# A change to a kernel

A Trainium2 kernel in raw Bass. Each change is traced through the code before it is run; then its result is given, and at the end why.

## The inputs

From the reference program:

~~~python
D_MODEL = 1024
BATCH = 1
SEQ = 256
DEPTH = 2
CHUNK = 64
EPS = 1e-6
CONV_CH = D_MODEL // 2
CONV_WIDTH = 31
GLA_HEADS = 4
GLA_DK = D_MODEL // 16
GLA_DV = D_MODEL // 8
GLA_GATE_RANK = 16
GLA_GATE_TAU = 16.0
FOX_HEADS = 16
FOX_HD = D_MODEL // FOX_HEADS
Q_BLOCK = 128
PEER_HEADS = 8
PEER_NKEYS = 128
PEER_N = PEER_NKEYS * PEER_NKEYS
PEER_QDIM = 256
PEER_TOPK = 16
PEER_TOKEN_BLOCK = 128
EVEN_IN = 2 * CONV_CH + 2 * GLA_HEADS * GLA_DK + 2 * GLA_HEADS * GLA_DV + GLA_GATE_RANK
ODD_IN = 3 * FOX_HEADS * FOX_HD + FOX_HEADS
DEPTH_2 = 1
HEAD_DIM = 64
NSA_HEADS = 8
NSA_KV_HEADS = 2
NSA_GROUP = NSA_HEADS // NSA_KV_HEADS
SB_HEADS = 8
CMP_BLOCK = 32
CMP_STRIDE = 16
CMP_HIDDEN = HEAD_DIM
SEL_BLOCK = 64
SEL_TOPK = 16
WINDOW = 512
NSA_QBLOCK = 64
SB_QBLOCK = 128
N_BUCKETS = 32
MAX_DISTANCE = 128
D_FF = 4 * D_MODEL
FORCED_BONUS = 1e4
NEG_BLOCK = -1e9
NEG_LOGIT = -1e30
Q_A_W = NSA_HEADS * HEAD_DIM
KV_A_W = NSA_KV_HEADS * HEAD_DIM
GATE_A_W = NSA_HEADS * 3
def setup_inputs(seed=0):
    out = dict(first_inputs(seed))
    for name, value in second_inputs(seed + 1).items():
        if name != "x":
            out[name + "_2"] = value
    return out
def setup_inputs(seed=0):
    import zlib
    import numpy as np
    out = dict(_drawn_inputs(seed))
    spreads = {}
    factors = {'ev_conv_ln_b': 5.232,
     'ev_gate_b': 3.277,
     'od_q_norm_g': 4.989,
     'od_k_norm_g': 5.228,
     'ffn_norm': 4.26,
     'rel_bias_2': 4.926,
     'norm1_g_2': 8.0,
     'norm2_g_2': 7.97,
     'cmp_pos_2': 3.343,
     'cmp_k_w1_2': 5.302,
     'cmp_k_w2_2': 5.366,
     'q_norm_g_2': 8.0,
     'k_norm_g_2': 8.0}
    for name, (base, spread) in spreads.items():
        noise = np.random.default_rng([zlib.crc32(name.encode()), seed]).standard_normal(out[name].shape)
        drawn = base * np.exp(spread * noise) if base else spread * noise
        out[name] = jnp.asarray(drawn.astype(out[name].dtype))
    for name, factor in factors.items():
        out[name] = (out[name] * factor).astype(out[name].dtype)
    return out
~~~

## The kernel

This version passes the check below. Parts that the changes do not touch are left out, as marked.

~~~python
from contextlib import ExitStack
import numpy as np
import concourse.bass as bass
import concourse.mybir as mybir
F32 = mybir.dt.float32
F32R = mybir.dt.float32r
U32 = mybir.dt.uint32
ALU = mybir.AluOpType
ACT = mybir.ActivationFunctionType
AX = mybir.AxisListType.X
T = 256
D = 1024
# ... lines 13 to 38 left out
NCST = _n
# ... lines 40 to 46 left out
NCOL = _n
# ... lines 48 to 89 left out
for _sem, _events in (
# ... lines 91 to 93 left out
        ("cmp_ac", "cmpS kc_sq kc_ln kc_r Lexp PcT"),
        ("cmp_ve", "blk hid hrep kc kc_v kcn lcS Lc Pc"),
# ... lines 96 to 103 left out
        on = TOLD_ON.get(name, name)
        assert self.giver.setdefault(on, giver) == giver, (name, giver)
        if on not in self.sem:
# ... lines 107 to 113 left out
class Done:
    def __init__(self, eng, ins, step):
        self.eng, self.ins, self.step = eng, ins, step
    def then_inc(self, name, *key):
        said = self.eng.marks.count(self.eng.name, name, key, self.step)
        if self.ins is not None:
            self.ins.then_inc(self.eng.marks.of(name), self.step)
        return said
class Engine:
    def __init__(self, name, marks, e):
        self.name, self.marks, self.e, self.seen, self.table = name, marks, e, {}, None
    def wait_ge(self, name, *key):
        if self.e is None:
            return
        sem, v = self.marks.of(name), self.marks.value[(name, *key)]
        if self.seen.get(sem.name, 0) < v:
            self.seen[sem.name] = v
            self.e.wait_ge(sem, v)
    def did(self, ins):
        return Done(self, ins, 1)
    def matmul(self, out, lhsT, rhs, start, stop, skip=False):
        return self.did(self.e and self.e.matmul(out, lhsT, rhs, start=start, stop=stop, skip_group_check=skip))
    def transpose(self, out, in_, identity):
        return self.did(self.e and self.e.transpose(out, in_, identity))
    def activation(self, out, in_, func, **kw):
        need = TABLE.get(func)
        if need and need != self.table:
            self.table = need
            if need == LNEXP and self.e:
                self.e.preload_act_table_set(need)
        return self.did(self.e and self.e.activation(out, in_, func, **kw))
# ... lines 145 to 149 left out
    def tensor_tensor(self, out, a, b, op):
        return self.did(self.e and self.e.tensor_tensor(out, a, b, op))
    def tensor_scalar(self, out, a, s1, op0, s2=None, op1=None):
        if op1 is None:
            return self.did(self.e and self.e.tensor_scalar(out, a, s1, None, op0))
        return self.did(self.e and self.e.tensor_scalar(out, a, s1, s2, op0, op1))
    def scalar_tensor_tensor(self, out, a, s, b, op0, op1):
        return self.did(self.e and self.e.scalar_tensor_tensor(out=out, in0=a, scalar=s, in1=b, op0=op0, op1=op1))
# ... lines 158 to 175 left out
    def dma_start(self, out, in_):
        return Done(self, self.e and self.e.dma_start(out, in_), 16)
LNEXP = "natural_log_exp_and_others"
TABLE = {ACT.Exp: LNEXP, ACT.Ln: LNEXP, ACT.Gelu: "gelu", ACT.Silu: "silu_and_others", ACT.Sigmoid: "sigmoid"}
MUL, ADD, SUB, MAX, MIN, EQ = ALU.mult, ALU.add, ALU.subtract, ALU.max, ALU.min, ALU.is_equal
COPY = ACT.Copy
class Piece:
    def __init__(self, g, name, at, width, slot, before):
        self.g, self.name, self.at, self.width, self.slot, self.before = g, name, at, width, slot, before
# ... lines 185 to 190 left out
def flat(pieces):
    at, out = 0, []
    for w in pieces:
        out.append((at, w))
        at += 128 * w
# ... lines 196 to 198 left out
WEIGHTS = {
    "ev_in": widths(EV_RANGES, 8), "ev_out": widths(FULL, 8), "od_in": widths(OD_RANGES, 8),
    "od_out": widths(FULL, 8), "wq0": widths(WQ_RANGES, 8), "wq1": widths(WQ_RANGES, 8),
    "ada": widths(ADA_RANGES, 8), "in2": widths(IN_RANGES, 8),
# ... lines 203 to 205 left out
def declare(nc, arrays):
    io = {}
    for name, a in arrays.items():
        io[name] = nc.dram_tensor(f"in_{name}", a.shape, F32, kind="ExternalInput").ap()
# ... lines 210 to 215 stand in the diff
    with ExitStack() as ctx:
        build(nc, io, ctx)
def build(nc, io, ctx):
    marks = Marks(nc, ctx)
    sb = lambda name, n: ctx.enter_context(nc.sbuf_tensor(name, [128, n], F32))
# ... lines 221 to 223 left out
    hTf = sb("hT", 2048)
# ... lines 225 to 229 left out
    xTf, cst, col, small = sb("xT", 2048), sb("cst", NCST), sb("col", NCOL), sb("small", 1024)
    gtmp = sb("gtmp", 512).rearrange("p (n t) -> p n t", n=2)
    PS = ctx.enter_context(nc.psum_tensor("PS", [128, 8, 512], F32))
    def in_f32r(name, lo, n):
        return nc.alloc_sbuf_tensor_at(f"r_{name}", [128, n], F32R, offset=mem_at + 4 * (A + lo))
# ... lines 235 to 242 left out
    xT, hT = chunks(xTf[:, :], 8), chunks(hTf[:, :], 8)
    def C(name, rows=128):
        lo, hi = CST[name]
        return cst[0:rows, lo:hi]
    def P(name, i=None):
        lo, hi = COL[name]
# ... lines 249 to 255 stand in the diff
    ring = {"n": 0, "holds": [None] * NW}
    def piece(name, p):
        at, w = flat(WEIGHTS[name])[p]
        slot = ring["n"] % NW
        ring["n"] += 1
        pieces.append(Piece(len(pieces), name, at, w, slot, ring["holds"][slot]))
# ... lines 262 to 289 left out
    def load(sp, x):
        if x.before:
            sp.wait_ge(*done(x.before))
        src = io[x.name][x.at:x.at + 128 * x.width].rearrange("(p f) -> p f", p=128)
        sp.dma_start(wring[x.slot][:, 0:x.width], src).then_inc(f"w{x.slot}", x.g)
    def hi(ac, n):
# ... lines 296 to 298 left out
        ac.activation(sh(n), parts[n].raw, COPY).then_inc("hi", n)
# ... lines 300 to 302 left out
    emptied = [None] * 8
    def mm_T(pe, n, out, s, start=True, stop=True, after_norm=None, after=None, k0=0):
# ... lines 305 to 307 left out
        for k in range(a):
            if after_norm is not None:
# ... lines 310 to 313 left out
            if after_norm is not None:
# ... lines 315 to 326 left out
        emptied[b] = evicted
    def block_R(pe, ns, banks, evicted):
        for _ in parts_R(pe, ns, banks, evicted):
            pass
    def parts_R(pe, ns, banks, evicted):
        for u, n in enumerate(ns):
# ... lines 333 to 335 left out
            for t in range(2):
                if u == 0 and emptied[banks[t]]:
                    pe.wait_ge(*emptied[banks[t]])
                out, toks = PS[:, banks[t], 0:parts[n].b], slice(128 * t, 128 * t + 128)
# ... lines 340 to 351 left out
    def square(ac, k, c, into=None):
        ac.wait_ge(*x_ready(k, c))
        ac.activation((hT if into is None else into)[:, c, :], xT[:, c, :], ACT.Square).then_inc("sq", k, c)
    def square_sum(pe, k, c, of=None):
# ... lines 356 to 358 left out
        last = pe.matmul(PS[:, 0, 0:256], ones, (hT if of is None else of)[:, c, :], c == 0, c == 7)
# ... lines 360 to 362 left out
    def norm_ac(ac, k, shift=None):
# ... lines 364 to 366 left out
        ac.activation(rr_, rr_, ACT.Exp, scale=-0.5).then_inc("rr", k)
        for c in range(8):
            ac.wait_ge("hP" if c % 4 == 3 else "h", k, c)
            if shift is None or c % 4 == 3:
                ac.activation(hhiv[:, c, :], hT[:, c, :], COPY).then_inc("hhi", k, c)
            else:
                ac.activation(hhiv[:, c, :], hT[:, c, :], ACT.Identity, bias=shift(c)).then_inc("hhi", k, c)
    def norm_ve(ve, k, n, gain, shift=None):
        lo(ve, n)
        ve.wait_ge("rr", k)
        def low(c):
# ... lines 378 to 380 left out
            else:
                ve.scalar_tensor_tensor(hlov[:, c, :], hT[:, c, :], shift(c), hhiv[:, c, :].bitcast(F32), ADD, SUB).then_inc("hlo", k, c)
# ... lines 383 to 388 left out
    def norm_po(po, k, gain, shift=None):
        po.wait_ge("rr", k)
        for c in (3, 7):
# ... lines 392 to 395 left out
            else:
                po.tensor_scalar(h, h, gain(c), MUL, shift(c), ADD).then_inc("hP", k, c)
# ... lines 398 to 427 left out
        emptied[b] = evicted
# ... lines 429 to 432 left out
        ac.activation(rr_, rr_, ACT.Exp, scale=-0.5).then_inc("rr", k)
# ... lines 434 to 439 left out
        emptied[b] = ("rrT", k)
    def turned_scale(ac, k, b):
        ac.wait_ge("rrTp", k)
        ac.activation(rrT, PS[:, b, 0:2], COPY).then_inc("rrT", k)
# ... lines 444 to 464 left out
    def bank_wait(pe, b):
        if emptied[b]:
            pe.wait_ge(*emptied[b])
# ... lines 468 to 486 left out
    gatef, rTf, yf, qkf, of, o2 = (take(1024) for _ in range(6))
# ... lines 488 to 522 left out
    def even_po(po):
# ... lines 524 to 537 left out
        for i, (c, w) in enumerate(TAPPED):
# ... lines 539 to 543 left out
            po.tensor_tensor(y[:, c, :], y[:, c, :] if w > 1 else tapped[(i - 1) % 8], tapped[i % 8], ADD).then_inc("convP", c, w)
    def even_ac(ac):
        ac.dma_start(col[:, :], io["cols"]).then_inc("col", 0)
        ac.dma_start(cst[:, 0:256], io["cst"][:, 0:256]).then_inc("one", 0)
# ... lines 548 to 576 left out
        ac.activation(w1, w1, ACT.Ln, bias=onet).then_inc("softplus", 0)
# ... lines 578 to 614 left out
        for c in range(2):
            for t in range(2):
                ac.wait_ge("kdT", c, t)
                ac.activation(kdrow[:, t, 128 * c:128 * c + 128], PS[:, 2 + 2 * c + t, 0:128], COPY).then_inc("kdrow", c, t)
# ... lines 619 to 635 left out
        ac.activation(rTf, rTf, ACT.Silu).then_inc("silu_r", 0)
        ac.wait_ge("col", 0)
        ac.activation(cs, P("c"), ACT.Silu).then_inc("cs", 0)
# ... lines 639 to 648 left out
        ac.activation(o2, o2, ACT.Exp, scale=-0.5).then_inc("orr", 0)
        for _ in product:
            pass
        ac.wait_ge("yb", 0)
        ac.activation(hhi[:, 1024:2048], yTf[:, 1024:2048], COPY).then_inc("yhi", 1)
# ... lines 654 to 659 left out
        ac.activation(mean, PS[:, 7, 0:256], COPY, scale=1.0 / 512).then_inc("meanS", 0)
# ... lines 661 to 665 left out
        ac.activation(mean, mean, ACT.Exp, scale=-0.5).then_inc("rstd", 0)
# ... lines 667 to 669 left out
        def silu(c):
            return ac.activation(yT[:, c, :], y[:, c, :], ACT.Silu, scale=P("lng", c), bias=P("lnb", c)).then_inc("actC")
        def convolved_high(c, of_silu):
            ac.wait_ge(*of_silu)
            ac.activation(hhiv[:, c, :], yT[:, c, :], COPY).then_inc("ya_hi", c)
# ... lines 675 to 693 left out
    def even_ve(ve):
# ... lines 695 to 735 left out
        def merge(i):
# ... lines 737 to 739 left out
            for half in range(2):
                rows = slice(64 * half, 64 * half + 64)
# ... lines 742 to 800 left out
        def taps():
            odd_sum = gate[:, 0, :]
            tap = lambda w: up[:, 2, w:w + 256]
            last = [ve.tensor_scalar(y[:, 2, :], tap(0), P("cw", 2), MUL, P("cb", 2), ADD).then_inc("dveC"), None]
# ... lines 805 to 807 left out
            for w in range(2, 31):
                into = odd_sum if w % 2 else y[:, 2, :]
                ve.wait_ge(*last[w % 2])
                last[w % 2] = ve.scalar_tensor_tensor(into, tap(w), P("cw", 4 * w + 2), into, MUL, ADD).then_inc("dveC")
                yield
            ve.wait_ge(*last[0])
            ve.tensor_tensor(y[:, 2, :], y[:, 2, :], odd_sum, ADD).then_inc("convV", 2)
# ... lines 815 to 850 left out
        for _ in tap:
# ... lines 852 to 881 left out
    def residual_out(ve, c):
        ve.wait_ge("wdone", EV_OUT[8 + c])
        ve.tensor_tensor(xT[:, c, :], PS[:, c, 0:256], xT[:, c, :], ADD).then_inc("x", 0, c)
    def even_pe(pe):
# ... lines 886 to 888 left out
        def levels(i):
# ... lines 890 to 898 left out
            for par in range(2):
                rows = slice(64 * par, 64 * par + 64)
# ... lines 901 to 933 left out
        for u, _ in enumerate(parts_R(pe, EV_IN[13:17], (6, 7), ("out", 16))):
# ... lines 935 to 939 left out
        for c in range(2):
            for t in range(2):
                b = 2 + 2 * c + t
                bank_wait(pe, b)
                pe.transpose(PS[:, b, 0:128], kd[:, 256 * c + 128 * t:256 * c + 128 * t + 128], ident).then_inc("kdT", c, t)
# ... lines 945 to 948 left out
        for n in range(3):
            rows, b = slice(64 * (n % 2), 64 * (n % 2) + 64), (6, 7, 2)[n]
# ... lines 951 to 959 left out
        for par in range(2):
            if par:
                gate_r(20)
            rows, b = slice(64 * par, 64 * par + 64), 4 + par
# ... lines 964 to 1049 left out
    def peer(layer):
# ... lines 1051 to 1057 left out
        tiles, ada = [], {}
# ... lines 1059 to 1068 left out
        for j in range(128):
            if j < 127:
                V.append(table("v", j + 1))
            if layer == 0 and 4 <= j < 124 and (j - 4) % 2 == 0 and (j - 4) % 10 < 8:
                pc, q = (j - 4) // 10, (j - 4) % 10 // 2
                at, w = flat(WEIGHTS["ada"])[pc]
                i = raw_tile(io["ada"][at:at + 128 * w].rearrange("(p f) -> p f", p=128)[:, 1024 * q:1024 * q + 1024])
                tiles[i].append(("ada", pc, q))
                ada[pc, q] = i
# ... lines 1078 to 1083 left out
        def peer_sp(sp):
# ... lines 1085 to 1090 left out
            sp.dma_start(keysb, io[f"keys{layer}"].rearrange("(p f) -> p f", p=128)).then_inc("keys", layer)
# ... lines 1092 to 1094 left out
            sp.dma_start(io["xs"], xTf[:, :]).then_inc("x_out", layer)
            for i, (src, freed, _) in enumerate(tiles):
                if i == 140:
                    sp.wait_ge("prod", layer, 63)
                    sp.wait_ge("x_out", layer)
                    sp.dma_start(xTf[:, :], io["xs"]).then_inc("x_in", layer)
# ... lines 1101 to 1116 left out
        def peer_ac(ac):
            qs = [n for p in WQ for n in p]
            for i, n in enumerate(qs):
# ... lines 1120 to 1125 left out
                ac.activation(qTb[p % 2][:, j, :], PS[:, (i + 1) % 4, 0:256], COPY).then_inc("q", layer, p, j)
# ... lines 1127 to 1130 left out
                if 1 <= i < 9:
                    c = (*OWN, 3, 7)[i - 1]
                    ac.wait_ge("hP" if c % 4 == 3 else "h", k, c)
                    ac.activation(hhiv[:, c, :], hT[:, c, :], COPY).then_inc("hhi", k, c)
# ... lines 1135 to 1138 left out
            for j in range(128):
# ... lines 1140 to 1143 left out
                if j in (C_FROM - 1, C_FROM):
                    t = j - C_FROM + 1
                    ac.wait_ge("eTp", layer, t)
                    w = slice(128 * t, 128 * t + 128)
                    for i in range(3):
                        ac.activation(eT[i][:, w], PS[:, 4 + t, 128 * i:128 * i + 128], COPY)
                    for i in range(2):
                        d = ac.activation(eT[3 + i][:, w], PS[:, 4 + t, 128 * i:128 * i + 128], COPY, scale=-1.0)
# ... lines 1152 to 1156 left out
                for g in GROUPS[j - 1] if j else []:
                    ac.wait_ge("prod", layer, g)
                    ac.activation(av[:, j:128, 4 * g:4 * g + 4], PS[:, 4 + g % 4, :].rearrange("p (t j) -> p j t", t=4)[:, j:128, :],
                                  COPY).then_inc("placed", layer, g)
# ... lines 1161 to 1177 left out
                    d = ac.activation(av[:, j, n:256], PS[:, j % 4, n:256], ACT.Gelu)
                d.then_inc("gelu", layer, j)
            ac.ready(LNEXP)
            for j in range(128):
# ... lines 1182 to 1187 stand in the diff
                ac.activation(mixed[:, i, :], PS[:, 4 + i, :], COPY).then_inc("rows_a", layer, i)
            for c in range(8):
                if layer == 0:
                    gained_hi(ac, 2, c, hhiv, lambda c: P("od_g", c))
# ... lines 1192 to 1207 left out
        def coef_high(ac, j):
# ... lines 1209 to 1216 left out
            ac.activation(CH[j % 3][:, :], av[:, j, :], COPY).then_inc("c_hi", layer, j)
# ... lines 1218 to 1231 left out
        def choices(ve):
            g, s = GT.rearrange("p (h k) -> p h k", h=16), SC.rearrange("p (h k) -> p h k", h=16)
            for t in range(2):
# ... lines 1235 to 1242 left out
                for dst, src in ((cand, v16), (ecand, f16)):
                    off = 0
                    for i0, i1, n in ((0, 1, 16), (1, 2, 8), (2, 3, 5), (3, 4, 4), (4, 5, 3), (5, 8, 2), (8, 16, 1)):
# ... lines 1246 to 1249 left out
                        d = ve.tensor_tensor(dv, x, z, ADD)
# ... lines 1251 to 1268 left out
                for h in range(8):
# ... lines 1270 to 1278 left out
                    d = ve.tensor_reduce(EF[:, 128 * t + 16 * h:128 * t + 16 * h + 16], hv, ADD).then_inc("dveC")
# ... lines 1280 to 1288 left out
            ve.wait_ge(*ve.tensor_reduce(st[:, 0:16], g, ADD).then_inc("dveC"))
# ... lines 1290 to 1293 left out
        def peer_ve(ve):
# ... lines 1295 to 1321 left out
            for j in range(128):
                lo(ve, (U + V)[j + 1])
                while spent * (C_FROM - 3) < COST * (j + 1):
                    did = next(pick, None)
                    if did is None:
# ... lines 1327 to 1355 left out
            for c in range(8):
                ve.wait_ge("turned", layer, c)
                ve.tensor_tensor(xT[:, c, :], PS[:, c, 0:256], xT[:, c, :], ADD).then_inc("x", k, c)
# ... lines 1359 to 1362 left out
        def modulation_ve(ve, j):
            pc, i = (j - 4) // 10, (j - 4) % 10
            if j < 4 or pc >= 12 or i % 2:
                return
            q = i // 2
            if q < 4:
# ... lines 1369 to 1398 stand in the diff
                pe.wait_ge("keys", layer)
                for t in range(2):
                    b = 4 + 2 * (p % 2) + t
                    bank_wait(pe, b)
# ... lines 1403 to 1419 left out
            for j in range(128):
                if j in (C_FROM - 2, C_FROM - 1):
                    t = j - C_FROM + 2
                    w, b = slice(128 * t, 128 * t + 128), 4 + t
# ... lines 1424 to 1426 left out
                    for i, m in enumerate((E1, E2, GT)):
                        last = pe.transpose(PS[:, b, 128 * i:128 * i + 128], m[:, w], ident)
# ... lines 1429 to 1469 left out
            for c in range(8):
# ... lines 1471 to 1478 left out
                for t in range(2):
                    last = pe.transpose(PS[:, c, 128 * t:128 * t + 128], mixed[:, 2 * q + t, 128 * (c % 4):128 * (c % 4) + 128], ident)
# ... lines 1481 to 1488 left out
    def soft_pe_b(pe, st, i, L, pn):
# ... lines 1490 to 1492 left out
        pe.transpose(PS[:, b, 0:128], L[i % 3][:, 256:384], ident)
        pe.transpose(PS[:, b, 128:256], L[i % 3][:, 0:128], ident)
        pe.transpose(PS[:, b, 256:384], L[i % 3][:, 128:256], ident).then_inc("probT", st, i)
        emptied[b] = ("pt", st, i)
# ... lines 1497 to 1501 left out
    def soft_ac_b(ac, st, i, PT):
# ... lines 1503 to 1505 left out
        ac.activation(PT[i % 2], PS[:, 2 + i % 2, 0:384], COPY).then_inc("pt", st, i)
    def soft_ve_a(ve, st, i, L, sm, bias):
# ... lines 1508 to 1511 left out
        ve.wait_ge(*ve.tensor_tensor(l, PS[:, i % 2, 0:384], bias, ADD).then_inc("biased", st, i))
        ve.tensor_reduce(s[:, 0:1], l[:, 0:256], MAX, negate=True)
        ve.tensor_reduce(s[:, 1:2], l[:, 256:384], MAX, negate=True).then_inc("rowmax", st, i)
    def soft_ve_b(ve, st, i, L, sm, mult=None):
# ... lines 1516 to 1518 left out
        if mult is not None:
# ... lines 1520 to 1524 left out
    def odd():
# ... lines 1526 to 1531 left out
        for p, _ in order:
# ... lines 1533 to 1549 left out
        sqk, rk, sq, r = (take(1024) for _ in range(4))
        L = [take(384) for _ in range(3)]
        PT = [take(384) for _ in range(2)]
        sm = [take(8) for _ in range(3)]
# ... lines 1554 to 1567 left out
        def planned(i, slot):
            return PLAN[i][slot] if slot < len(PLAN.get(i, ())) else None
        def odd_sp(sp):
            for p, _ in order:
# ... lines 1572 to 1577 stand in the diff
            for m in range(8):
                po.wait_ge("out", MORE[m])
                w = (q if m < 4 else k_)[:, 4 + m % 4, :]
                po.tensor_tensor(w, w, rr_, MUL).then_inc("scaled_more", m)
        def out_ac(ac, dst, n, b):
            ac.wait_ge("wdone", n)
            ac.activation(dst, PS[:, b, 0:256], COPY).then_inc("out", n)
# ... lines 1585 to 1602 left out
        def between_ac(ac, m):
# ... lines 1604 to 1609 left out
            elif m is not None:
                if m < 8:
                    out_ac(ac, (q if m < 4 else k_)[:, 4 + m % 4, :], MORE[m], 6 + m % 2)
                elif m == 11:
                    v_ac(ac, MORE[m], (6, 7), 1)
                hi(ac, MORE[m + 2])
        def odd_ac(ac):
            ns = MAIN + MORE
            hi(ac, ns[1])
            scale_ac(ac, 2)
            for i, n in enumerate(MAIN):
                if i == 12:
                    v_ac(ac, n, (3, 4), 0)
                hi(ac, ns[i + 2])
                if i == 3:
                    turned_scale(ac, 2, 7)
# ... lines 1626 to 1642 left out
            for i in range(19):
# ... lines 1644 to 1652 left out
                if i >= 3 and (i - 3) % 2:
                    h = i - 3
                    ac.wait_ge("pv", "od", h)
                    ac.activation(oT[:, h // 2, :], PS[:, 4 + (h // 2) % 2, 0:256], COPY).then_inc("oT", h // 2)
                between_ac(ac, planned(i, 1))
                for c in SPLIT.get(i, ()):
                    ac.wait_ge("oT", c)
                    ac.wait_ge("wdone", NV2[3])
                    ac.activation(hhiv[:, c, :], oT[:, c, :], COPY).then_inc("ohi", c)
# ... lines 1662 to 1680 left out
        def half_add(ve, n):
            ve.wait_ge("wdone", OUT[0][n])
            ve.tensor_tensor(xT[:, n, :], PS[:, 6 + n % 2, 0:256], xT[:, n, :], ADD).then_inc("xh", n)
        def odd_ve(ve):
            ve.wait_ge("x", 1, 7)
            ve.tensor_scalar(qg, P("qg", 0), 0.125, MUL).then_inc("qg", 0)
            ve.tensor_tensor(two[:, :], ident[:, 0:16], ident[:, 32:48], ADD).then_inc("two", 0)
# ... lines 1688 to 1695 left out
            for i, n in enumerate(MAIN + MORE[0:2]):
# ... lines 1697 to 1700 left out
                if i == 7:
# ... lines 1702 to 1704 left out
                    ve.wait_ge(*ve.tensor_tensor_scan(z16, C("ones", 16)[:, 0:1].broadcast_to([16, 256]), f2[0:16, :], 0.0, MUL, ADD).then_inc("dveC"))
# ... lines 1706 to 1756 left out
        def odd_pe(pe):
# ... lines 1758 to 1787 left out
            for i in range(19):
                if i < 16:
                    h, b = i, i % 2
                    rows, c = slice(64 * (h % 2), 64 * (h % 2) + 64), h // 2
# ... lines 1792 to 1796 left out
                    pe.matmul(t0, q[rows, c, 0:128], k_[rows, c, 0:128], False, True, skip=True).then_inc("logits", "od", i)
# ... lines 1798 to 1823 left out
    def residual_add(ve, k, ns, c, gate=None):
        ve.wait_ge("wdone", ns[c])
        if gate is None:
            ve.tensor_tensor(xT[:, c, :], PS[:, c, 0:256], xT[:, c, :], ADD).then_inc("x", k, c)
        else:
            ve.scalar_tensor_tensor(xT[:, c, :], PS[:, c, 0:256], gate(c), xT[:, c, :], MUL, ADD).then_inc("x", k, c)
    def last():
# ... lines 1831 to 1882 left out
        L = [take(384) for _ in range(3)]
        PT = [take(384) for _ in range(2)]
        sm = [take(8) for _ in range(3)]
        Fv = L[0]
        blk = osbf[:, 0:960].rearrange("p (a i c) -> p a i c", a=2, i=32)
        hid15 = PT[0][:, 0:256]
# ... lines 1889 to 1909 left out
        hidr, hidl = ([in_f32r(f"h{w}{u}", at + 2048 * u, 2048) for u in range(3)] + [last_]
                      for w, at, last_ in (("h", 1024, hhi), ("l", 7168, hlo)))
        hidden = [(arena[:, 7168:13312] if i < 24 else hTf)[:, 256 * (i % 24):256 * (i % 24) + 256] for i in range(32)]
        wideh, widel = (chunks(in_f32r(f"wide{w}", at, 2112)[:, :], 8) for w, at in (("h", 14912), ("l", 17024)))
# ... lines 1914 to 1917 left out
        def last_sp(sp):
# ... lines 1919 to 1921 left out
            sp.dma_start(io["fd"].rearrange("(h n) -> h n", h=8), Fv[0:8, :]).then_inc("fd_w", 0)
            sp.wait_ge("fd_w", 0)
            sp.dma_start(ma_f.rearrange("p (h n) -> p h n", h=8),
                         bass.AP(io["fd_t"], 0, [[1, 128], [384, 8], [1, 256]])).then_inc("fd_r", 0)
# ... lines 1926 to 1934 left out
        def last_po(po):
            po.wait_ge("gs", 2)
            norm_po(po, 4, lambda c: gs1[:, c:c + 1], lambda c: mod[:, c:c + 1])
            for j in range(7):
                po.wait_ge("up_n", j)
                po.wait_ge("up_s", j)
                po.tensor_tensor(hT[:, j, :], ma[:, j, :], mb[:, j, :], ADD).then_inc("mix", j)
                po.wait_ge("mixhi", j)
                po.tensor_tensor(hlov[:, j, :], hT[:, j, :], hhiv[:, j, :].bitcast(F32), SUB).then_inc("mixlo", j)
        def fill_ac(ac):
            for i, n in enumerate(FILL):
# ... lines 1946 to 1948 left out
                if i < 4:
                    ac.activation(qb[:, i, :], PS[:, b, 0:256], COPY, scale=0.125).then_inc("out", n)
                elif i < 8:
                    ac.activation(kb[:, i - 4, :], PS[:, b, 0:256], COPY).then_inc("out", n)
                elif i == 11:
                    for t in range(2):
                        ac.activation(vb[:, t, :], PS[:, 6 + t, :], COPY).then_inc("out", n, t)
                elif 12 <= i < 20:
                    ac.wait_ge("flip", 3)
                    ac.activation(ma[:, i - 12, :], PS[:, b, 0:256], COPY).then_inc("out", n)
                elif i >= 20:
                    ac.activation(mb[:, i - 20, :], PS[:, b, 0:256], COPY).then_inc("out", n)
                hi(ac, NEXT[i + 2])
                yield
            for c in range(4):
                ac.wait_ge("onsa", c)
                ac.activation(kvr[:, 256 * c:256 * c + 256], onsa[:, c, :], COPY).then_inc("onhi", c)
                yield
        def last_ac(ac):
            ac.wait_ge("bias_mm", 0)
            ac.activation(Fv[0:8, :], PS[0:8, 6, 0:384], COPY).then_inc("bias", 0)
            norm_ac(ac, 4, lambda c: mod[:, c:c + 1])
            ns = FIRST + FILL
            hi(ac, ns[1])
            for i, n in enumerate(FIRST):
                if i < 8:
                    ac.wait_ge("wdone", n)
                    ac.activation(kvT[:, i, :] if i < 4 else qa[:, i - 4, :], PS[:, FIRST_BANK[i], 0:256], COPY).then_inc("out", n)
                elif i == 11:
                    ac.wait_ge("wdone", n)
                    for t in range(2):
                        ac.activation(vnsa[:, t, :], PS[:, 4 + t, 0:256], COPY)
# ... lines 1981 to 1992 left out
                elif i == 9:
                    for m in (0, 512):
                        ac.wait_ge("hn_ss", "qa", m)
                        ac.activation(rq[:, m:m + 512], PS[:, m // 512, :], ACT.Ln, scale=1.0 / 64, bias=epst).then_inc("hn_ln", "qa", m)
                    ac.wait_ge("hn_ln", "qa", 512)
                    ac.activation(rq, rq, ACT.Exp, scale=-0.5).then_inc("hn_r", "qa")
# ... lines 1999 to 2005 stand in the diff
                if i < 16:
                    soft_ac_a(ac, "ns", i, L, sm)
                next(fill)
                if 2 <= i < 18:
                    soft_ac_b(ac, "ns", i - 2, PT)
                if i >= 3 and items[i - 3][1:] == (1, 1):
                    c = items[i - 3][0]
                    ac.wait_ge("nsa", c)
                    ac.activation(onsa[:, c, :], PS[:, 4 + c % 2, 0:256], COPY).then_inc("onsa", c)
# ... lines 2015 to 2023 left out
                elif i == 5:
                    ac.wait_ge("PcTp", 0)
                    for hk in range(2):
                        ac.activation(PcT[:, hk, :, :].rearrange("p t n -> p (t n)"), PS[:, 5, 256 * hk:256 * hk + 256], COPY).then_inc("PcT", hk)
            for i in range(11):
# ... lines 2029 to 2043 left out
                if i == 9:
                    for _ in fill:
                        pass
                if i >= 3 and (i - 3) % 2:
                    c = (i - 3) // 2
                    ac.wait_ge("sb", i - 3)
                    ac.wait_ge(*ac.activation(osb[:, c, :], PS[:, 4 + c % 2, 0:256], COPY).then_inc("osb", c))
                    ac.activation(qar[:, 256 * c:256 * c + 256], osb[:, c, :], COPY).then_inc("oshi", c)
            def sigmoid(half, of, name):
                w = slice(1024 * half, 1024 * half + 1024)
                ac.wait_ge("out", (NA, NB)[name == "sig_b"][4 * half + 3])
                ac.activation(of[:, w], of[:, w], ACT.Sigmoid).then_inc(name, half)
            def mix_high(j):
                ac.wait_ge(*(("mix", j) if j < 7 else ("mix_last", 0)))
                ac.activation(hhiv[:, j, :], hT[:, j, :], COPY).then_inc("mixhi", j)
# ... lines 2059 to 2079 left out
            def hidden_high(i):
                ac.wait_ge("hid2", i)
                ac.activation(hidr[i // 8][:, 256 * (i % 8):256 * (i % 8) + 256], hidden[i], COPY).then_inc("hidhi", i)
# ... lines 2083 to 2099 left out
                ve.wait_ge("onhi", c)
                ve.tensor_tensor(onr[:, 256 * c:256 * c + 256], onsa[:, c, :], kvr[:, 256 * c:256 * c + 256].bitcast(F32), SUB).then_inc("onlo", c)
                yield
        def last_ve(ve):
# ... lines 2104 to 2110 stand in the diff
            ve.wait_ge("gs", 2)
            norm_ve(ve, 4, N1[0], lambda c: gs1[:, c:c + 1], lambda c: mod[:, c:c + 1])
            ve.wait_ge(*ve.memset(hid, 0.0).then_inc("dveC"))
            ve.wait_ge(*ve.memset(hrep, 0.0).then_inc("dveC"))
            ve.wait_ge(*ve.memset(vblk, 0.0).then_inc("dveC"))
            def blocks(a):
                ve.wait_ge("out", N1[a])
                kview = kvT[:, a, :].rearrange("p (c j) -> p j c", j=16)
                for half in range(2):
                    d = ve.tensor_tensor(blk[:, a, 16 * half:16 * half + 16, :], kview[:, :, half:half + 15],
                                         pos[:, 16 * half:16 * half + 16].rearrange("p (i o) -> p i o", o=1).broadcast_to([128, 16, 15]), ADD)
                d.then_inc("blk", a)
# ... lines 2123 to 2163 left out
            def gates():
                gaf = ga.rearrange("p t n -> p (t n)")
                ve.wait_ge("out", N2[3], 1)
                ve.wait_ge(*ve.tensor_scalar(gaf, gaf, 1.0, ADD).then_inc("dveC"))
                ve.wait_ge(*ve.reciprocal(gaf, gaf).then_inc("dveC"))
            def compressed(i):
# ... lines 2170 to 2173 left out
                elif i == 1:
                    for g in range(4):
                        rows = slice(32 * g, 32 * g + 32)
                        d = ve.tensor_copy(vblk[rows, :, g, :], PS[rows, 5, 64:192].rearrange("p (k d) -> p k d", k=2))
# ... lines 2178 to 2181 left out
                elif i == 3:
                    ve.wait_ge("lc", 0)
                    for hk in range(2):
                        d = ve.tensor_tensor(Lc[:, hk, :, :, 0:15].rearrange("p t g c -> p (t g) c"),
                                             PS[:, 5, 256 + 128 * hk:384 + 128 * hk].rearrange("p (n c) -> p n c", c=16)[:, :, 0:15],
                                             BC[:, hk, :, :, 0:15].rearrange("p t g c -> p (t g) c"), ADD).then_inc("lcS", hk)
# ... lines 2188 to 2190 left out
                elif i == 4:
# ... lines 2192 to 2197 left out
                    ve.wait_ge(*ve.tensor_reduce(cm[:, 0:16], L3, ADD).then_inc("dveC"))
# ... lines 2199 to 2218 left out
            for i in range(11):
                if i < 8:
                    ve.wait_ge("log1p", i)
                    ve.scalar_tensor_tensor(A1[i % 3], PS[:, i % 4, 0:384], 0.0, A1[i % 3], MAX, ADD).then_inc("softz", i)
# ... lines 2223 to 2225 left out
            for _ in fill:
# ... lines 2227 to 2241 left out
            ve.tensor_tensor(hT[:, 7, :], ma[:, 7, :], mb[:, 7, :], ADD).then_inc("mix_last", 0)
# ... lines 2243 to 2246 left out
            shift = mod[:, 24:32].rearrange("p (c o) -> p c o", o=1)
# ... lines 2248 to 2251 left out
            for c in range(1, 8):
                residual_add(ve, 4, OUT2, c - 1, lambda c: mod[:, 16 + c:17 + c])
# ... lines 2254 to 2258 left out
            residual_add(ve, 4, OUT2, 7, lambda c: mod[:, 16 + c:17 + c])
            for c in (6, 7):
                gained_lo(ve, 5, c, widel[:, :, 0:256], wideh[:, :, 0:256], g2)
            def hidden_low(i):
                r = slice(256 * (i % 8), 256 * (i % 8) + 256)
# ... lines 2264 to 2280 left out
            for c, ns in enumerate(W2):
# ... lines 2282 to 2284 left out
                if c:
                    residual_add(ve, 5, ends, c - 1, lambda c: mod[:, 40 + c:41 + c])
            residual_add(ve, 5, ends, 7, lambda c: mod[:, 40 + c:41 + c])
        def fill_pe(pe):
            for i, n in enumerate(NQB + NKB):
                block_T(pe, n, 6 + i % 2, ("out", n))
                yield
            yield from parts_R(pe, NVB, (6, 7), ("out", NVB[3]))
            for i, n in enumerate(NA + NB):
# ... lines 2294 to 2299 stand in the diff
            emptied[6] = ("bias", 0)
            def flip(p):
                pe.wait_ge("fd_r", 0)
                bank_wait(pe, 6 + p % 2)
                pe.matmul(PS[:, 6 + p % 2, :], C("flip"), ma_f[:, 512 * p:512 * p + 512], True, True).then_inc("flip", p)
                emptied[6 + p % 2] = ("B", p)
# ... lines 2306 to 2318 stand in the diff
                    flip(i - 4)
                if i == 5:
                    pe.wait_ge("hn_sq", "k12")
                    bank_wait(pe, 2)
                    pe.matmul(PS[:, 2, :], C("bd64"), sq[:, 1024:1536], True, True).then_inc("hn_ss", "k12", 0)
                    emptied[2] = ("hn_ln", "k12", 0)
            compress(0)
            for u, _ in enumerate(parts_R(pe, N2, (4, 5), ("out", N2[3]))):
# ... lines 2327 to 2329 left out
            for a in range(2):
                bank_wait(pe, a)
                pe.wait_ge("cmpS", a)
                pe.matmul(PS[:, a, 0:15], hid15[0:15, 128 * a:128 * a + 128], ident[0:15, 0:15], True, True).then_inc("hidT", a)
                emptied[a] = ("hid", a)
            fill = fill_pe(pe)
            def compressed(i):
                if i == 0:
                    pe.wait_ge("hrep", 0)
                    bank_wait(pe, 5)
                    for hk in range(2):
                        rows = slice(64 * hk, 64 * hk + 64)
                        pe.matmul(PS[rows, 5, 0:15], P("kw2")[rows, :], hid[rows, 0:15], True, True)
                        m = pe.matmul(PS[:, 5, 64 + 64 * hk:128 + 64 * hk], hrep[rows, :], P("vw2")[rows, :], True, True)
# ... lines 2344 to 2352 left out
                elif i == 2:
                    pe.wait_ge("kcn", 0)
                    bank_wait(pe, 5)
                    for hk in range(2):
                        rows = slice(64 * hk, 64 * hk + 64)
                        for t in range(2):
                            for g in range(4):
                                n = 256 + 128 * hk + 64 * t + 16 * g
                                m = pe.matmul(PS[:, 5, n:n + 15], qa[rows, g, 128 * t:128 * t + 128], kcT[rows, 0:15], True, True)
# ... lines 2362 to 2365 left out
                elif i == 5:
                    pe.wait_ge("Pc", 0)
                    bank_wait(pe, 5)
                    for hk in range(2):
                        for t in range(2):
                            m = pe.transpose(PS[:, 5, 256 * hk + 128 * t:256 * hk + 128 * t + 128], Pc[:, hk, t, :, :].rearrange("p g c -> p (g c)"), ident)
# ... lines 2372 to 2375 left out
            for i in range(19):
                if i < 16:
                    c, hk, br = items[i]
                    rows, b = slice(64 * hk, 64 * hk + 64), i % 2
                    bank_wait(pe, b)
                    pe.matmul(PS[:, b, 0:256], qa[rows, c, 128:256], kvT[rows, 2 + br, :], True, True, skip=True)
                    pe.matmul(PS[:, b, 256:384], qa[rows, c, 0:128], kvT[rows, 2 + br, 0:128], False, True, skip=True).then_inc("logits", "ns", i)
# ... lines 2383 to 2386 left out
                if i >= 3:
# ... lines 2388 to 2393 left out
                    at = 128 * br + 64 * hk
                    pe.matmul(out, vnsa[:, 0, at:at + 64], p[:, 0:256], br == 0, False, skip=True)
                    m = pe.matmul(out[:, 128:256], vnsa[:, 1, at:at + 64], p[:, 256:384], False, False, skip=True)
                    m.then_inc("pv", "ns", i - 3)
                    if (br, hk) == (1, 1):
                        pe.wait_ge("PcT", 1)
                        for kv in range(2):
                            rows = PS[64 * kv:64 * kv + 64, b, 0:256]
                            for t in range(2):
                                m = pe.matmul(rows[:, 128 * t:128 * t + 128], vblk[:, kv, c, :], PcT[:, kv, t, :], False, t == 1, skip=True)
# ... lines 2404 to 2406 left out
            for i in range(11):
                if i < 8:
                    rows, c, b = slice(64 * (i % 2), 64 * (i % 2) + 64), i // 2, i % 4
# ... lines 2410 to 2412 left out
                    pe.matmul(ps[:, 0:256], kb[rows, c, 0:128], qb[rows, c, :], True, False, skip=True)
                    pe.matmul(ps[:, 256:384], kb[rows, c, 128:256], qb[rows, c, 128:256], False, False, skip=True)
                    pe.matmul(ps[:, 0:128], ident, C("sbm"), False, False, skip=True)
                    pe.matmul(ps[:, 256:384], ident, C("sbm"), False, False, skip=True).then_inc("z", i)
# ... lines 2417 to 2485 left out
    def sync(sp):
        for i in range(4):
            sp.dma_start(xTf[:, 512 * i:512 * i + 512], io["xT"][:, 512 * i:512 * i + 512]).then_inc(f"x{i}", 0)
        load(sp, pieces[0])
        load(sp, pieces[1])
        sp.dma_start(gw2, io["gw2"]).then_inc("gw2", 0)
        sp.dma_start(small[0:32, 512:520], io["rel"]).then_inc("rel", 0)
        sp.wait_ge(f"w{pieces[1].slot}", pieces[1].g)
        load(sp, pieces[2])
        sp.dma_start(cst[:, 256:], io["cst"][:, 256:]).then_inc("cst", 0)
        for s in stages:
            s[0](sp)
        for c in range(8):
            sp.wait_ge("x", 5, c)
            sp.dma_start(io["out"][:, 256 * c:256 * c + 256], xT[:, c, :]).then_inc("stored", c)
# ... lines 2501 to 2516 left out
    programs = (("sp", sync), ("po", gpsimd), ("ac", scalar), ("ve", vector), ("pe", tensor))
# ... lines 2518 to 2598 left out
~~~

## The check

Each version is built for the chip and then run in the instruction-level simulator with its race detector on. The run must end, and the outputs must be finite and agree with the reference within bounds. A version can fail by a data race, a semaphore race, a deadlock, NaN or inf, wrong values, a read of memory that it has not written, or a refusal by the build. The simulator fills memory that was never written with NaN and refuses most reads of bytes that still belong to an earlier tile.

## Change 1, to the kernel above

~~~diff
--- before.py
+++ after.py
@@ -210,6 +210,8 @@
     io["out"] = nc.dram_tensor("out_0", (128, 8 * T), F32, kind="ExternalOutput").ap()
     io["fd_t"] = nc.dram_tensor("fd", (8 * 384,), F32, kind="Internal")
     io["fd"] = io["fd_t"].ap()
+    io["md_t"] = nc.dram_tensor("md", (12 * 512,), F32, kind="Internal")
+    io["md"] = io["md_t"].ap()
     io["xs"] = nc.dram_tensor("xs", (128, 2048), F32, kind="Internal").ap()
     return io
 def program(nc, io):
@@ -249,7 +251,8 @@
         return col[:, lo:hi] if i is None else col[:, lo + i:lo + i + 1]
     ident, ones = C("ident"), C("ones")
     gw2, rr_ = small[0:16, 0:256], small[:, 256:512]
-    ada_sum = small[:, 0:512]
+    ada_sum = [hTf[:, 512 * i:512 * i + 512] for i in range(4)]
+    ada_row, ada_in = small[:, 0:512], small[0:48, 640:768]
     tbl, epst, onet = small[0:33, 512:520], small[:, 520:521], small[:, 521:522]
     cs, mod = small[:, 528:536], small[:, 536:584]
     pieces, parts, uses = [], [], {}
@@ -1182,6 +1185,8 @@
                 if j < 127:
                     coef_high(ac, j + 1)
                     hi(ac, V[j + 1])
+                if j:
+                    modulation_ac(ac, j - 1)
             hi(ac, V[127] + 1)
             for i in (0, 2):
                 ac.wait_ge("mixed", layer, i)
@@ -1369,30 +1374,45 @@
                 n = ada[pc, q]
                 r_ = raw[n % 4]
                 ve.wait_ge(f"raw{n % 4}", layer, n)
+                s = ada_sum[pc % 4]
                 if q == 0:
                     ve.wait_ge("cs", 0)
-                    if pc:
-                        ve.wait_ge("ada_sum", pc - 1)
-                    d = ve.tensor_scalar(ada_sum, r_[:, 0:512], cs[:, 0:1], MUL)
+                    if pc >= 4:
+                        ve.wait_ge("ada_rows", pc // 4 - 1)
+                    d = ve.tensor_scalar(s, r_[:, 0:512], cs[:, 0:1], MUL)
                 else:
                     ve.wait_ge("ada", pc, q - 1)
-                    d = ve.scalar_tensor_tensor(ada_sum, r_[:, 0:512], cs[:, 2 * q:2 * q + 1], ada_sum, MUL, ADD)
+                    d = ve.scalar_tensor_tensor(s, r_[:, 0:512], cs[:, 2 * q:2 * q + 1], s, MUL, ADD)
                 ve.wait_ge(*d.then_inc("dveC"))
-                ve.scalar_tensor_tensor(ada_sum, r_[:, 512:1024], cs[:, 2 * q + 1:2 * q + 2], ada_sum, MUL, ADD).then_inc("ada", pc, q)
-            else:
-                ve.wait_ge("ada_sum", pc)
-                ve.tensor_tensor(mod[:, 4 * pc:4 * pc + 4], PS[:, pc % 4, 0:4], P("adab")[:, 4 * pc:4 * pc + 4], ADD).then_inc("mod", pc)
+                ve.scalar_tensor_tensor(s, r_[:, 512:1024], cs[:, 2 * q + 1:2 * q + 2], s, MUL, ADD).then_inc("ada", pc, q)
+        def four_pieces(j):
+            pc = (j - 4) // 10
+            if layer or j < 4 or pc >= 12 or pc % 4 != 3 or (j - 4) % 10 != 8:
+                return None
+            return pc // 4
         def modulation_pe(pe, j):
-            pc = (j - 4) // 10
-            if layer or j < 4 or pc >= 12 or (j - 4) % 10 != 8:
+            g = four_pieces(j)
+            if g is None:
                 return
-            b = pc % 4
-            bank_wait(pe, b)
-            pe.wait_ge("ada", pc, 3)
+            bank_wait(pe, g)
+            pe.wait_ge("ada", 4 * g + 3, 3)
             for m in range(4):
-                last = pe.matmul(PS[:, b, m:m + 1], ada_sum[:, 128 * m:128 * m + 128], ones[:, 0:1], True, True)
-            last.then_inc("ada_sum", pc)
-            emptied[b] = ("mod", pc)
+                last = pe.matmul(PS[32 * m:32 * m + 1, g, :], ones[:, 0:1], ada_sum[m], True, True)
+            last.then_inc("ada_rows", g)
+            emptied[g] = ("ada_row", g, 3)
+        def modulation_ac(ac, j):
+            g = four_pieces(j)
+            if g is None:
+                return
+            ac.wait_ge("ada_rows", g)
+            if g:
+                ac.wait_ge("ada_out", g - 1, 3)
+            for m in range(4):
+                d = ac.activation(ada_row[32 * m:32 * m + 1, :], PS[32 * m:32 * m + 1, g, :], COPY).then_inc("ada_row", g, m)
+            ac.wait_ge(*d)
+            for m in range(4):
+                at = 512 * (4 * g + m)
+                ac.dma_start(io["md"][at:at + 512].rearrange("(o n) -> o n", o=1), ada_row[32 * m:32 * m + 1, :]).then_inc("ada_out", g, m)
         def peer_pe(pe):
             def score(p):
                 pe.wait_ge("q", layer, p, 3)
@@ -1572,6 +1592,8 @@
                 load(sp, uses["od_in", p])
             for p in range(2):
                 load(sp, uses["od_out", p])
+            sp.wait_ge("ada_out", 2, 3)
+            sp.dma_start(ada_in, io["md"].rearrange("(m n) -> m n", n=128)).then_inc("ada_in", 0)
         def odd_po(po):
             po.wait_ge("x", 1, 0)
             po.memset(cz[:, :].bitcast(F32), 0.0).then_inc("zero", "cz")
@@ -1999,7 +2021,8 @@
                     ac.ready(TABLE[ACT.Silu])
                     for a in range(2):
                         ac.wait_ge("cmp", a)
-                        ac.activation(hid15[0:15, 128 * a:128 * a + 128], PS[0:15, 3 - a, 0:128], ACT.Silu).then_inc("cmpS", a)
+                        ac.activation(hid15[0:15, 128 * a:128 * a + 64], PS[0:15, 3 - a, 0:64], ACT.Silu)
+                        ac.activation(hid15[0:15, 128 * a + 64:128 * a + 128], PS[0:15, 6 + a, 0:64], ACT.Silu).then_inc("cmpS", a)
                     ac.ready(LNEXP)
             fill = fill_ac(ac)
             for i in range(19):
@@ -2104,7 +2127,8 @@
             ve.wait_ge("rel", 0)
             ve.wait_ge("cst", 0)
             ve.tensor_copy(tbl[32:33, :], C("negrow", 33)[32:33, :]).then_inc("tbl", 0)
-            ve.wait_ge("mod", 11)
+            ve.wait_ge("ada_turned", 0)
+            ve.wait_ge(*ve.tensor_tensor(mod, PS[:, 7, 0:48], P("adab"), ADD).then_inc("mod", 0))
             ve.scalar_tensor_tensor(gs1, mod[:, 8:16], 1.0, P("n1"), ADD, MUL).then_inc("gs", 1)
             ve.scalar_tensor_tensor(gs2, mod[:, 32:40], 1.0, P("n2"), ADD, MUL).then_inc("gs", 2)
             ve.tensor_scalar(qg, P("q2", 0), 0.125, MUL).then_inc("qg", 1)
@@ -2294,6 +2318,10 @@
                 block_T(pe, n, 6 + i % 2, ("out", n))
                 yield
         def last_pe(pe):
+            bank_wait(pe, 7)
+            pe.wait_ge("ada_in", 0)
+            pe.transpose(PS[:, 7, 0:48], ada_in, ident[0:48, 0:48]).then_inc("ada_turned", 0)
+            emptied[7] = ("mod", 0)
             bank_wait(pe, 6)
             pe.wait_ge("tbl", 0)
             pe.matmul(PS[0:8, 6, 0:384], tbl, C("hot", 33), True, True).then_inc("bias_mm", 0)
@@ -2306,13 +2334,17 @@
             def compress(a):
                 x = uses["cw1", a]
                 wi = wring[x.slot][:, 0:x.width].rearrange("p (i n) -> p i n", i=32)
-                bank_wait(pe, 3 - a)
+                heads = ((slice(0, 64), 3 - a), (slice(64, 128), 6 + a))
+                for _, b in heads:
+                    bank_wait(pe, b)
                 pe.wait_ge(f"w{x.slot}", x.g)
                 pe.wait_ge("blk", a)
                 for i in range(32):
-                    m = pe.matmul(PS[0:15, 3 - a, 0:128], blk[:, a, i, :], wi[:, i, :], i == 0, i == 31)
+                    for rows, b in heads:
+                        m = pe.matmul(PS[0:15, b, 0:64], blk[rows, a, i, :], wi[rows, i, rows], i == 0, i == 31)
                 m.then_inc("cmp", a)
-                emptied[3 - a] = ("cmpS", a)
+                for _, b in heads:
+                    emptied[b] = ("cmpS", a)
             for i, n in enumerate(N1 + N0):
                 block_T(pe, n, FIRST_BANK[i], ("out", n), after_norm=None if i else 4)
                 if i >= 4:
~~~

### Trace

1. The diff, hunk by hunk.
- Adds an internal DRAM tensor `md` of 12*512 floats.
- `ada_sum` becomes four views `hTf[:, 512*i:512*i+512]`. `ada_row = small[:, 0:512]` and `ada_in = small[0:48, 640:768]` are new.
- The ACT coefficient loop gains `modulation_ac(ac, j - 1)` for j ≥ 1.
- `modulation_ve` uses `ada_sum[pc % 4]` and drops the per-piece `mod` addition. `modulation_pe` runs for g = 0, 1, 2 only, into bank g, partitions 0/32/64/96. `modulation_ac` copies four rows into `ada_row` and issues four DMAs on `ada_out`.
- `odd_sp` waits for `ada_out` and loads `ada_in`.
- The compressed MLP's Silu is split over banks 3-a and 6+a.
- `last_ve` waits for `ada_turned` and adds `adab` to 48 columns at once.
- `last_pe` adds a transpose into bank 7.
- `compress` is split into two K=64 halves.

2. When do the pieces run? `four_pieces(j)` needs (j-4)//10 = 3, 7 or 11 and (j-4)%10 = 8, so j = 42, 82, 122. ACT serves them at its own j = 43, 83, 123, after `coef_high(ac, j + 1)` and `hi(ac, V[j + 1])`. PE at j = 42 therefore already has its coefficient for 43. For group 0, ACT waits there for `ada_rows`, which follows `ada` (3, 3), and then for its own copies. No cycle appears here.

3. Is the accumulator reused safely? Piece 0 fills view 0 and piece 3 fills view 3. The PE wait on `("ada", 3, 3)` is on DVE's last step, so its count covers pieces 0 to 2. Piece 4 reuses view 0 after `ve.wait_ge("ada_rows", 0)`, raised on the last of four matmuls. TensorE matmuls complete in program order, so all four reads have ended. This closes.

4. Are the matmuls right? `lhsT = ones[:, 0:1]` is [128,1], `rhs` is [128,512], and the output is [1,512], exactly one bank. The Trainium skill's PSUM page says that a starting matmul clears bits over the bank on only the quadrants it writes. The four outputs lie in quadrants 0 to 3, and each is a single-step group. Values are the partition sums wanted.

5. Does `hTf` still hold something live in peer layer 0? The printed high parts read `hT[:, c, :]` in the query stage, before the coefficient loop. Whether a left-out line takes those columns for another table is not visible. The later `square` that writes `hT` needs x updated from PE's `turned`, which follows the last `ada_rows` in PE order. The printed lines close it.

6. `ada_row` reuse between groups. For g = 1, ACT waits for `("ada_out", 0, 3)`. Each DMA adds 16, so the target is 64, and only group 0 has been issued. For g = 2 the target is 128. Full totals are awaited, so early partial increments cannot satisfy them. The copies themselves are awaited with `ac.wait_ge(*d)` before the DMAs start. Closed within the group sequence.

7. What touches `ada_row` after group 2? ACT at j = 123 issues four DMAs reading `ada_row[32 * m:32 * m + 1, :]`, columns 0 to 511 of `small` at partitions 0, 32, 64 and 96. But `rr_ = small[:, 256:512]`. Columns 256 to 511 of those partitions are common to both. The next stage, `odd_ac`, calls `hi(ac, ns[1])` and then `scale_ac(ac, 2)`, and the norm code does `ac.activation(rr_, rr_, ACT.Exp, scale=-0.5).then_inc("rr", k)`, which writes all 128 partitions of `rr_`. Is there a wait on `("ada_out", 2, 3)`, value 192, before it?

8. `ada_out` is a new event, so only added lines can wait on it. There are two. `if g: ac.wait_ge("ada_out", g - 1, 3)` reaches at most group 1, value 128. `sp.wait_ge("ada_out", 2, 3)` stands on SP, at the end of `odd_sp`, after all `od_in` and both `od_out` loads. What follows it on SP is the load of `ada_in`, whose consumer is the transpose in `last_pe`. Nothing leads back to ACT before `scale_ac(ac, 2)`.

9. Can program order on ACT serve instead? A DMA is only issued from the ACT sequencer. The DMA page says that the ordering available is the completion semaphore, reached at its full increment. ACT being in order does not make its outstanding DMA finish reading before a later activation writes. The DMA was started about five loop trips before the peer stage ends, so it will probably have finished in time, yet no semaphore relation says so. This is an unordered read-then-write on `small[32m, 256:512]`. The old `ada_sum` in the same columns was read by PE and closed by the `mod` chain, not by a DMA.

10. DRAM `md`: group g, row m writes 512*(4g+m) onward, ending at 6144. The load `"(m n) -> m n"` with n = 128 gives 48 rows. SP waits for 192, the total of 12 DMAs. Row 4pc+i becomes column 4pc+i after the transpose, which matches the `adab` columns. The identity is 48x48, and the output is [128,48]. VectorE takes one PSUM input. Correct.

11. `compress`: the row halves begin at partitions 0 and 64 with K = 64 and write different banks. Each bank holds one accumulation group with its own start at i = 0. PE completes in order, so `cmp` on the last covers both. ACT reads 64 columns from each bank into `hid15` and increments after the second. The sums equal the old ones if the weights are block diagonal, which the old two-head layout implies but no printed line shows.

12. Banks 6 and 7 in `compress`: they wait for the most recent `B` or `mod` event. DVE's `B` lines are left out, so their place against `blk` cannot be settled. Bank 7's first flip waits for `mod`, which DVE raises at the start of `last_ve`; that closes.

13. Weighing. Arithmetic and the three-group handshake hold. The clear fault is the last group's `ada_row` DMAs on ACT against the odd stage's write to `rr_`, with no wait on their completion on any path between. A detector that follows semaphore order should report it, before anything in the last stage. It would escape only if judged by elapsed time. Forecast: a data race in SBUF.

Verdict before the run: it fails with a data race (chance of passing: 27 in 100).

### Result

The version failed with a data race.

~~~text
RaceCondition: Single-core race (core 0)
WRITE(small) without proper synchronization with prior op READ(small) that updates s_ada_out to 144, but this WRITE only waited on s_ada_out >= 128. The prior op is SDMA packets on HWDGE queue of Activation (qActDynamicHW) engines 0 (#10 on engine 0).
Prior Instruction I-3998 : ACT DMACopy wait:S[s_ada_row]>=12 out=[dt.float32@md_set+4096:[[512, 1], [1, 512]]] in=[dt.float32@small_set:[[1024, 1], [1, 512]]] queue=qActDynamicHW mode=Copy oob_is_err=True cce_op=AluOpType.bypass single_packet=False ant_dge_precooked=True  update:S[s_ada_out]+=16
Current Instruction I-4050 : ACT Activation wait:S[s_ss]>=3 out=[dt.float32@small_set+256:[[1024, 128], [1, 256]]] in=[dt.float32@PS_set:[[4096, 128], [1, 256]], dt.float32@small_set+520:[[1024, 128], [1, 1]], 0.0009765625, 0] func=ActivationFunctionType.Ln  update:S[s_ln]++1
~~~

## Trying a fix

Steps 7 to 9 found it: I-3998 is the last group's first row DMA, whose completion takes `ada_out` to 144; I-4050 is the Ln writing `small` from column 256, with only 128 awaited. ACT needs `("ada_out", 2, 3)`, value 192, before any `rr_` write.

~~~diff
--- before.py
+++ after.py
@@ -1189,4 +1189,6 @@
                     modulation_ac(ac, j - 1)
             hi(ac, V[127] + 1)
+            if layer == 0:
+                ac.wait_ge("ada_out", 2, 3)
             for i in (0, 2):
                 ac.wait_ge("mixed", layer, i)
~~~

ACT has issued all twelve row DMAs before the new wait, so 192 is reachable and no cycle appears. It stands after the coefficient loop and before the odd stage's norm, so every later ACT write to `small` follows the four reads. Layer 1 issues none and skips it. What remains is what the first fault may have hidden: earlier users of `ada_in` columns 640 to 767 in left-out lines, and banks 6 and 7 in `compress`. Chance of passing: 72 in 100.

The patched version passed the check.

The run confirms that 192 on ACT after the coefficient loop removes the race and that no further fault shows in the simulator; the patched version was not run on a chip. The patch cures the fault and keeps the whole change. It gives up one overlap: the `mixed` copies and `gained_hi` now wait for the row DMAs too, though the printed lines need the wait only ahead of `scale_ac(ac, 2)` in `odd_ac`.

## Why change 1 failed

The Trainium skill's DMA page decides the case: only the full semaphore count tells that a DMA is done, so issue order on ACT does not protect its source. Before the change no printed DMA read these columns; TensorE did, and the `mod` events followed its reads. On a chip the order is equally missing, but the DMAs start several coefficient trips earlier, so whether bytes would be corrupted is not run and unclear.

The trace in hindsight. The forecast was right, for the real cause. Steps 7 to 9 decided it, and they hold. The recounts agree: 64 and 128 for the group waits, 192 for twelve DMAs, 6144 floats, 48 rows.

Step 7 quoted the `Exp` write. The reported write is the `Ln` of the norm, whose line is left out, so the quoted line is likely a later writer of the same columns.

Steps 5, 11 and 12 rested on left-out lines or an inferred block-diagonal layout. The patched version keeps the `hTf` views, the split `compress` and banks 6 and 7 unchanged and passes, so those doubts close for the simulator.

To carry over. When a change makes a DMA the last reader of a scratch buffer that shares columns with another name, find the next writer of those columns, on the issuing engine too, and check that it is ordered after a wait for the last DMA's full count, on its own engine or through another, and not only after the previous group's.
